# A change to a kernel

A Trainium2 kernel in Tile. Each change is traced through the code before it is run; then its result is given, and at the end why.

## The inputs

From the reference program:

~~~python
D_MODEL = 1024
BATCH = 1
SEQ = 128
DEPTH = 2
DEC_BATCH = 1
DEC_SEQ = 256
PAST_LEN = 128
GRID_W = 64
HEAD_DIM = 64
BRANCH_W = D_MODEL // 2
GLA_HEADS = 4
GLA_DV = BRANCH_W // GLA_HEADS
GLA_DK = GLA_DV // 2
GLA_LOWRANK = 16
GLA_TAU = 16.0
GLA_CHUNK = 32
SWA_Q_HEADS = BRANCH_W // HEAD_DIM
SWA_KV_HEADS = 2
SWA_GROUP = SWA_Q_HEADS // SWA_KV_HEADS
SWA_WINDOW = 128
SWA_BLOCK = 128
NA_HEADS = BRANCH_W // HEAD_DIM
NA_ROWS = 8
NA_COLS = 16
MLP_HIDDEN = 4 * D_MODEL
ROPE_BASE = 10000.0
EPS = 1e-6
Q_BLOCK = 128
SPLIT_SIZES = (
    GLA_HEADS * GLA_DK, GLA_HEADS * GLA_DK, GLA_HEADS * GLA_DV, GLA_HEADS * GLA_DV,
    GLA_LOWRANK, GLA_LOWRANK,
    SWA_Q_HEADS * HEAD_DIM, SWA_KV_HEADS * HEAD_DIM, SWA_KV_HEADS * HEAD_DIM,
    NA_HEADS * HEAD_DIM, NA_HEADS * HEAD_DIM, NA_HEADS * HEAD_DIM,
    D_MODEL, D_MODEL, D_MODEL,
)
IN_W = sum(SPLIT_SIZES)
kernel_name = "hybrid_prefix_diffusion_trunk_step"
~~~

The reference program's inputs, by name, type and shape:

~~~text
x_prompt: float32 [1, 128, 1024]
x_sample: float32 [1, 256, 1024]
state_gla: float32 [1, 2, 2, 4, 64, 128]
cache_swa_k: float32 [1, 2, 128, 2, 64]
cache_swa_v: float32 [1, 2, 128, 2, 64]
cache_na_k: float32 [1, 2, 128, 8, 64]
cache_na_v: float32 [1, 2, 128, 8, 64]
c: float32 [1, 1024]
c_ctx: float32 [1024]
w_mod: float32 [2, 1024, 6144]
b_mod: float32 [2, 6144]
norm1: float32 [2, 1024]
norm2: float32 [2, 1024]
w_in: float32 [2, 1024, 6944]
w_a2_f: float32 [2, 16, 256]
b_a_f: float32 [2, 256]
w_a2_b: float32 [2, 16, 256]
b_a_b: float32 [2, 256]
gla_onorm: float32 [2, 128]
qn_swa: float32 [2, 64]
kn_swa: float32 [2, 64]
sink_swa: float32 [2, 8]
qn_na: float32 [2, 64]
kn_na: float32 [2, 64]
rpb_na: float32 [2, 8, 15, 31]
w_pa: float32 [2, 512, 1024]
w_pb: float32 [2, 512, 1024]
w_pc: float32 [2, 512, 1024]
w_o: float32 [2, 1024, 1024]
w_fc1: float32 [2, 1024, 4096]
w_fc2: float32 [2, 4096, 1024]
~~~

## The kernel

This version passes the check below. Parts that the changes do not touch are left out, as marked.

~~~python
from contextlib import ExitStack
import numpy as np
import concourse.bass as bass
import concourse.tile as tile
from concourse import mybir
from concourse._compat import with_exitstack
F32 = mybir.dt.float32
F32R = mybir.dt.float32r
U8 = mybir.dt.uint8
I32 = mybir.dt.int32
AF = mybir.ActivationFunctionType
ALU = mybir.AluOpType
AX = mybir.AxisListType
D = 1024
KT = 8
T = 384
DEPTH = 2
HID = 4096
EPS = 1e-6
BIG = 1.0e30
LEVELS = (64, 32, 16, 8, 4, 2, 1)
OFF = dict(aq=0, ak=256, av=512, ar=1024, al=1536, bq=1568, bk=2080, bv=2208, cq=2336, ck=2848, cv=3360)
GOFF = dict(a=3872, b=4896, c=5920)
CONDS = ((0, slice(0, 128)), (1, slice(128, 384)))
_PAR = [("c", 16)]
# ... lines 26 to 28 left out
PAR = {}
# ... lines 30 to 33 left out
NPAR = _o
@with_exitstack
def trunk_kernel(ctx: ExitStack, tc: tile.TileContext, A: dict):
    nc = tc.nc
    PSUM = bass.MemoryType.PSUM
    pers = ctx.enter_context(tc.tile_pool(name="pers", bufs=1))
    wpool = ctx.enter_context(tc.tile_pool(name="wpool", bufs=3))
    small = ctx.enter_context(tc.tile_pool(name="small", bufs=4))
    npool = ctx.enter_context(tc.tile_pool(name="npool", bufs=1))
    pmm = ctx.enter_context(tc.tile_pool(name="pmm", bufs=4, space=PSUM))
    pbx = ctx.enter_context(tc.tile_pool(name="pbx", bufs=3, space=PSUM))
    pmd = ctx.enter_context(tc.tile_pool(name="pmd", bufs=1, space=PSUM))
    dram = ctx.enter_context(tc.tile_pool(name="dram", bufs=1, space=bass.MemoryType.DRAM))
    def act(out, in_, func=AF.Copy, **kw):
        nc.scalar.activation(out=out, in_=in_, func=func, **kw)
    def tt(out, a, b, op):
        nc.vector.tensor_tensor(out=out, in0=a, in1=b, op=op)
    def stt(out, a, s, b, op0, op1):
        nc.vector.scalar_tensor_tensor(out=out, in0=a, scalar=s, in1=b, op0=op0, op1=op1)
    def ts(out, a, s1, op0, s2=None, op1=None):
        if op1 is None:
            nc.vector.tensor_scalar(out, a, s1, None, op0=op0)
        else:
            nc.vector.tensor_scalar(out, a, s1, s2, op0=op0, op1=op1)
    def mm(out, lhsT, rhs, start=True, stop=True):
        nc.tensor.matmul(out, lhsT, rhs, start=start, stop=stop)
    def mid(ap, n):
        p, m = ap.shape
        return ap.rearrange("p (o m) -> p o m", o=1).to_broadcast([p, n, m])
    def last(ap, n):
        p, m = ap.shape
        return ap.rearrange("p (m o) -> p m o", o=1).to_broadcast([p, m, n])
    def load(name, shape, dt=F32):
        t = pers.tile(shape, dt, name=name)
        nc.sync.dma_start(out=t, in_=A[name])
        return t
    par = load("par", [128, NPAR])
    ident = load("ident", [128, 128])
    def P(n):
        return par[:, PAR[n]]
    xt = {}
    def alloc_x(ct):
        return pers.tile([128, T], F32, tag=f"x{ct}", name=f"x{ct}")
    xdram = dram.tile([D, T], F32, name="xdram")
    def load_x(ct, src):
        xt[ct] = alloc_x(ct)
        nc.sync.dma_start(out=xt[ct], in_=src[ct * 128:(ct + 1) * 128, :])
    for ct in range(KT):
        load_x(ct, A["x"])
    ones = pers.tile([128, 256], F32, name="ones")
    nc.vector.memset(ones, 1.0)
    sT = pers.tile([128, KT, 32], F32, name="sT")
    nc.gpsimd.memset(sT, 0.0)
    th = small.tile([128, 16], F32, tag="s16", name="th")
# ... lines 88 to 90 left out
    consts = {}
    def late_consts():
        consts["swam"] = load("swam", [128, 2, T])
        for name, shape in (("lvl", [128, len(LEVELS) * 128]), ("colok", [128, 64])):
            r = wpool.tile([128, 1024], F32, tag="raw", name="mraw", bufs=NRAW)[:, :shape[1]]
            nc.sync.dma_start(out=r, in_=A[name])
            consts[name] = pers.tile(shape, U8, name=name)
# ... lines 98 to 101 left out
        for i in range(2):
            t_ = pers.tile([128, 640], F32, name=f"tb{i}")
# ... lines 104 to 106 left out
    def rstd(ss, n, inv):
        xe = small.tile([128, 16], F32, tag="rx", name="rx")[:, :n]
        y = small.tile([128, 16], F32, tag="ry", name="ry")[:, :n]
        t = small.tile([128, 16], F32, tag="rt", name="rt")[:, :n]
        ts(xe, ss, inv, ALU.mult, EPS, ALU.add)
        ts(y.bitcast(I32), xe.bitcast(I32), -0.5, ALU.mult, 1597463007.0, ALU.add)
        ts(xe, xe, -0.5, ALU.mult)
        for _ in range(3):
            tt(t, y, y, ALU.mult)
            tt(t, t, xe, ALU.mult)
            stt(y, t, 1.5, y, ALU.add, ALU.mult)
        return y
    class Unit:
        alloc = None
        pre = None
        def __init__(self, srcs, comp, split=True, needs=()):
            self.srcs, self.comp, self.split, self.needs = srcs, comp, split, needs
        def load(self):
            if self.alloc:
                self.raw = self.alloc()
            else:
                self.raw = wpool.tile([128, 1024], F32, tag="raw", name="raw", bufs=NRAW)
            for dst, src in self.srcs:
                nc.sync.dma_start(out=dst(self.raw), in_=src)
        def cut(self):
            if not self.split:
                return
            self.hi = wpool.tile([128, 1024], F32R, tag="whi", name="whi", bufs=NHI)
            self.lo = wpool.tile([128, 1024], F32R, tag="wlo", name="wlo", bufs=NHI)
            n = self.n
            act(self.hi[:, :n], self.raw[:, :n])
            tt(self.lo[:, :n], self.raw[:, :n], self.hi[:, :n], ALU.subtract)
    units = []
    def add_unit(srcs, comp, n=1024, split=True, needs=()):
        u = Unit(srcs, comp, split, needs)
        u.n = n
        units.append(u)
    modcol = [pers.tile([128, 48, 2], F32, name=f"modcol{l}") for l in range(DEPTH)]
    a1 = [pers.tile([128, KT, 2], F32, name=f"a1_{l}") for l in range(DEPTH)]
    a2 = [pers.tile([128, KT, 2], F32, name=f"a2_{l}") for l in range(DEPTH)]
    g1 = [pers.tile([128, KT, 2], F32, name=f"g1_{l}") for l in range(DEPTH)]
    mdst = {}
    def mod_cols(l, acc, n, pt, dst, bias):
        for i in range(n):
            nc.tensor.transpose(pt[:, i, :], acc[:, i * 128:(i + 1) * 128], ident)
        v = pt.rearrange("p n (j r) -> p n r j", j=4)[:, :, 0:2, :]
        nc.vector.tensor_reduce(out=dst, in_=v, axis=AX.X, op=ALU.add)
        tt(dst, dst, last(bias, 2), ALU.add)
    def mod_units(l, cc, acc_alloc, raw_alloc=None):
        w = A["w_mod"][l].rearrange("(k p) n -> p k n", p=128)
        out = []
        for u in range(4):
            def comp(un, u=u):
                if u == 0:
                    mdst["ps"] = pmd.tile([128, 512], F32, tag="md", name="md")
# ... lines 162 to 166 left out
                if u == 3:
                    acc = acc_alloc()
                    act(acc, ps)
                    pc = pbx.tile([128, 4, 128], F32, tag="bx", name="pc")
# ... lines 171 to 183 left out
    def mod_first(kt, raws, acc_alloc):
        w = A["w_mod"][0].rearrange("(k p) n -> p k n", p=128)
        class U:
            needs, n, pre = (), 0, None
            def load(self):
                self.raw = []
                for s_ in range(2):
                    r = raws(s_)
                    nc.sync.dma_start(out=r, in_=w[:, :, s_ * D + kt * 128:s_ * D + kt * 128 + 128])
                    self.raw.append(r)
            def cut(self):
                pass
            def comp(self, _):
                ps = pmd.tile([128, 4, 128], F32, tag="md", name="md")
                for s_ in range(2):
                    for k in range(KT):
                        j = k % 4
                        mm(ps[32 * j:32 * j + 32, s_, :], sT[:, k, :], self.raw[s_][:, k, :], k < 4, k >= 4)
                acc = acc_alloc()[:, 0:256]
                act(acc, ps[:, 0:2, :].rearrange("p s n -> p (s n)"))
                m = modcol[0][:, 0:16, :].rearrange("p (s k) c -> p k s c", s=2)[:, kt]
                mod_cols(0, acc, 2, ps[:, 2:4, :], m, P("bm0")[:, 0:16].rearrange("p (s k) -> p k s", s=2)[:, kt])
                stt(a1[0][:, kt, :], m[:, 1, :], 1.0, P("n10")[:, kt:kt + 1].to_broadcast([128, 2]), ALU.add, ALU.mult)
        return U()
    nst = {}
    def norm_acc(ct):
        sq = npool.tile([128, T], F32, tag="nsq", name="nsq", bufs=2)
        act(sq, xt[ct], AF.Square)
        if ct == 0:
            nst["acc"] = npool.tile([128, T], F32, tag="nacc", name="nacc", bufs=1)
# ... lines 214 to 216 left out
        if ct < KT - 2:
            return
        src = nst["acc"] if ct == KT - 2 else sq
        ps = pbx.tile([128, 4], F32, tag="bx", name="nss")
        for t in range(3):
            mm(ps[:, t:t + 1], src[:, t * 128:(t + 1) * 128], ones[:, 0:1])
        if ct == KT - 2:
            nst["ss"] = small.tile([128, 4], F32, tag="nss", name="nsum", bufs=1)
            ts(nst["ss"][:, 0:3], ps[:, 0:3], 1.0 / D, ALU.mult, EPS, ALU.add)
        else:
            nst["ps"] = ps
    hs = {}
    def norm_head():
        n = small.tile([128, 16], F32, tag="nch", name="nch", bufs=1)
# ... lines 231 to 234 left out
        for _ in range(3):
            for c in range(3):
                c1 = slice(c, c + 1)
                stt(t[:, c1], y[:, c1], xh[:, c1], y[:, c1], ALU.mult, ALU.mult)
            stt(y, t, 1.5, y, ALU.add, ALU.mult)
        pr = pbx.tile([128, T], F32, tag="bx", name="nrs")
        for c in range(3):
            mm(pr[:, c * 128:(c + 1) * 128], y[:, c:c + 1].to_broadcast([128, 128]), ident)
        rs = npool.tile([128, T], F32, tag="nacc", name="nrb", bufs=1)
        act(rs, pr)
        nst["pr"], nst["rs"] = pr, rs
        hs["hh"] = pers.tile([128, KT, T], F32R, tag="hh", name="hh")
        hs["hl"] = pers.tile([128, KT, T], F32R, tag="hl", name="hl")
    def norm_kt(kt, sc, sh, halloc):
        hh, hl = hs["hh"][:, kt, :], hs["hl"][:, kt, :]
        u = npool.tile([128, T], F32, tag="nsq", name="nu", bufs=2)
        tt(u, xt[kt], nst["pr"] if kt == 0 else nst["rs"], ALU.mult)
        h = halloc()
        for c, s_ in CONDS:
            act(hh[:, s_], u[:, s_], AF.Identity, scale=sc[:, kt, c:c + 1], bias=sh[:, kt, c:c + 1])
            ts(h[:, s_], u[:, s_], sc[:, kt, c:c + 1], ALU.mult, sh[:, kt, c:c + 1], ALU.add)
        tt(hl, h, hh, ALU.subtract)
    tasks = []
    done = set()
    def spawn(name, gen):
        tasks.append((name, gen))
    def step(width=2):
        for name, gen in tasks[:width]:
            try:
                with tc.high_priority(offset=HP):
                    next(gen)
            except StopIteration:
                tasks.remove((name, gen))
                done.add(name)
    def drain(names):
        n = 0
        while not all(x in done for x in names):
            step()
            n += 1
            assert n < 100000
    def run(us, rate, la_load=4, la_cut=2):
        n = len(us)
        for i in range(-la_load, n):
            if i + la_load < n:
                us[i + la_load].load()
            if 0 <= i + la_cut < n and i + la_cut >= 0:
                us[i + la_cut].cut()
            if i >= 0:
                u = us[i]
                if u.needs:
                    drain(u.needs)
                if u.pre:
                    u.pre()
                u.comp(u)
                for _ in range(rate(i) if callable(rate) else rate):
                    step()
    def feat_units(w, c0, nk, xin, evac, first_needs=(), nc_=2):
        out = []
        stt_ = {}
        kk = 8 // nc_
        nu = nk // kk
        wid = 128 * nc_
        for u in range(nu):
            def comp(un, u=u):
                hh, hl = xin()
                for c in range(nc_):
                    if u == 0:
                        stt_[c] = pmm.tile([128, T], F32, tag="mm", name="mmf")
                    ps = stt_[c]
                    for i in range(kk):
                        kt = kk * u + i
                        a = i * wid + c * 128
                        wh, wl = un.hi[:, a:a + 128], un.lo[:, a:a + 128]
                        mm(ps, wh, hh(kt), kt == 0, False)
                        mm(ps, wh, hl(kt), False, False)
                        mm(ps, wl, hh(kt), False, kt == nk - 1)
                    if u == nu - 1:
                        evac(c, ps)
            src = w[u * kk * 128:(u + 1) * kk * 128, c0:c0 + wid].rearrange("(k p) n -> p k n", p=128)
            un = Unit([(lambda r: r.rearrange("p (k n) -> p k n", k=kk), src)], comp,
                      needs=first_needs if u == 0 else ())
            un.n = 1024
            out.append(un)
        return out
    def tok_units(l, pieces, evac):
# ... lines 320 to 323 left out
        for u in range(4):
            def comp(un, u=u):
                for t in range(3):
                    if u == 0:
                        stt_[t] = pmm.tile([128, 512], F32, tag="mm", name="mmt")
# ... lines 329 to 349 left out
    def h_in():
        hh, hl = hs["hh"], hs["hl"]
        return (lambda k: hh[:, k, :]), (lambda k: hl[:, k, :])
    def x_update(l, ct, ps, gate):
        for c, s in CONDS:
            stt(xt[ct][:, s], ps[:, s], gate[:, ct, c:c + 1], xt[ct][:, s], ALU.mult, ALU.add)
    def mixer(l, mp):
        M = {}
        us = []
        def mt(shape, tag, bufs, name, dt=F32):
            return mp.tile(shape, dt, tag=tag, name=name, bufs=bufs)
        def t2(name, n=512):
            return mt([128, 512], "t2", 4, name)[:, :n]
        def t3(name):
            return mt([128, 770], "t3", 6, name)
        def w25(name):
            return mt([128, 640], "w25", 4, name)
        def bx(shape, name):
            return pbx.tile(shape, F32, tag="bx", name=name)
# ... lines 369 to 382 left out
        def new_oT(m):
            M["oTh" + m] = mt([128, 4, T], "oTh", 2, "oTh", F32R)
            M["oTl" + m] = mt([128, 4, T], "oTl", 2, "oTl", F32R)
        def prep():
            kctx = t2("kctx", 128)
            nc.sync.dma_start(out=kctx, in_=A["cache_swa_k"][0, l].rearrange("t h d -> t (h d)"))
            nc.sync.dma_start(out=M["vB"][:, 3, :], in_=A["cache_swa_v"][0, l].rearrange("t h d -> t (h d)"))
            kc2 = t2("kc2")
            nc.sync.dma_start(out=kc2, in_=A["cache_na_k"][0, l].rearrange("t h d -> t (h d)"))
            nc.sync.dma_start(out=M["vC"][:, 3, :], in_=A["cache_na_v"][0, l].rearrange("t h d -> t (h d)"))
            rope = consts["rope"]
            tq = M["tq"]
            ts(M["gq"], P(f"qs{l}"), 0.125, ALU.mult)
            ts(M["gc"], P(f"qc{l}"), 0.125, ALU.mult)
            ts(M["on"], P(f"on{l}"), 0.5, ALU.mult)
            for i, (g, s) in enumerate(((P(f"qs{l}"), 0.125), (P(f"ks{l}"), 1.0))):
                gv = g.rearrange("p (a h e) -> p a h e", a=2, h=2)
                for t in range(2):
                    stt(tq[:, 2 * i, t, :], rope[:, 0, t, :], s, g, ALU.mult, ALU.mult)
                    sv = rope[:, 1, t, :].rearrange("p (a h e) -> p a h e", a=2, h=2)
                    ov = tq[:, 2 * i + 1, t, :].rearrange("p (a h e) -> p a h e", a=2, h=2)
                    for h in range(2):
                        stt(ov[:, :, h, :], sv[:, :, h, :], s, gv[:, :, 1 - h, :], ALU.mult, ALU.mult)
            yield
            ps = bx([128, 128], "pk")
            nc.tensor.transpose(ps, kctx, ident)
            act(M["kTB"][:, 384:512], ps)
            ps = bx([128, 4, 128], "pk")
            for j in range(4):
                nc.tensor.transpose(ps[:, j, :], kc2[:, j * 128:(j + 1) * 128], ident)
            act(M["kTC"][:, :, 128:256], ps)
            nc.vector.tensor_copy(M["kTC"][:, :, 512:640], M["kTC"][:, :, 128:256])
            yield
        def b_norm(t):
            a = qk[t]
            sq = t3("sq")[:, :640]
            act(sq, a, AF.Square)
            ss = small.tile([128, 16], F32, tag="ss", name="ss")
            nc.vector.tensor_reduce(out=ss[:, 0:10], in_=sq.rearrange("p (h d) -> p h d", d=64), axis=AX.X, op=ALU.add)
            yield
            y = rstd(ss[:, 0:10], 10, 1.0 / 64)
            a3 = a.rearrange("p (h d) -> p h d", d=64)
            tt(a3, a3, last(y, 64), ALU.mult)
            yield
            if t == 0:
                o = t3("bo")[:, :640]
                tt(o[:, :512].rearrange("p (j t d) -> p t j d", j=4, t=2), a[:, :512].rearrange("p (t j d) -> p t j d", t=2, j=4),
                   M["gq"].rearrange("p (o q d) -> p o q d", o=1, q=1).to_broadcast([128, 2, 4, 64]), ALU.mult)
                tt(o[:, 512:].rearrange("p (h d) -> p h d", d=64), a3[:, 8:10, :], mid(P(f"ks{l}"), 2), ALU.mult)
                nc.gpsimd.dma_start(out=A["o_swa_k"][l], in_=o[:, 512:])
                a = o
            else:
                o1, o2 = t3("o1")[:, :640], t3("o2")[:, :640]
                for i, (c0, nh) in enumerate(((0, 8), (512, 2))):
                    av = a[:, c0:c0 + nh * 64]
                    tC, tS = M["tq"][:, 2 * i, t - 1, :], M["tq"][:, 2 * i + 1, t - 1, :]
                    tt(o1[:, c0:c0 + nh * 64].rearrange("p (h d) -> p h d", d=64), av.rearrange("p (h d) -> p h d", d=64),
                       mid(tC, nh), ALU.mult)
                    a5 = av.rearrange("p (n a h e) -> p n a h e", a=2, h=2, e=16)
                    o5 = o2[:, c0:c0 + nh * 64].rearrange("p (n a h e) -> p n a h e", a=2, h=2, e=16)
                    s4 = tS.rearrange("p (o a h e) -> p o a h e", o=1, a=2, h=2)
                    for h in range(2):
                        tt(o5[:, :, :, h, :], a5[:, :, :, 1 - h, :], s4[:, :, :, h, :].to_broadcast([128, nh, 2, 16]), ALU.mult)
                v = "p (t j d) -> p t j d"
                tt(a[:, :512].rearrange("p (j t d) -> p t j d", j=4, t=2), o1[:, :512].rearrange(v, t=2, j=4),
                   o2[:, :512].rearrange(v, t=2, j=4), ALU.add)
                tt(a[:, 512:], o1[:, 512:], o2[:, 512:], ALU.add)
            yield
            ps = bx([128, 4, 128], "pq")
            for j in range(4):
                nc.tensor.transpose(ps[:, j, :], a[:, j * 128:(j + 1) * 128], ident)
            act(M["qTB"][:, :, t * 128:(t + 1) * 128], ps)
            ps = bx([128, 128], "pk")
            nc.tensor.transpose(ps, a[:, 512:], ident)
            act(M["kTB"][:, t * 128:(t + 1) * 128], ps)
            yield
        def c_norm(t, z, isk):
            ss = small.tile([128, 16], F32, tag="ss", name="ss")
            sq = t2("csq")
            act(sq, z, AF.Square)
            nc.vector.tensor_reduce(out=ss[:, 0:8], in_=sq.rearrange("p (h d) -> p h d", d=64), axis=AX.X, op=ALU.add)
            yield
            y = rstd(ss[:, 0:8], 8, 1.0 / 64)
            z3 = z.rearrange("p (h d) -> p h d", d=64)
            tt(z3, z3, last(y, 64), ALU.mult)
            yield
            if isk and t == 0:
                kn = t2("kn")
                tt(kn.rearrange("p (h d) -> p h d", d=64), z3, mid(P(f"kr{l}"), 8), ALU.mult)
                nc.gpsimd.dma_start(out=A["o_na_k"][l], in_=kn)
            c0 = (0, 256, 384)[t]
            dst, g = (M["kTC"][:, :, c0:c0 + 128], P(f"kc{l}")) if isk else (M["qTC"][:, :, t * 128:(t + 1) * 128], M["gc"])
            ps = bx([128, 4, 128], "pq")
            for j in range(4):
                nc.tensor.transpose(ps[:, j, :], z[:, j * 128:(j + 1) * 128], ident)
            act(dst, ps, AF.Identity, scale=g)
            yield
        def attn_prompt(m):
            qT = M["qT" + m]
            for half in range(2):
                r = slice(64 * half, 64 * half + 64)
                ps = bx([128, 4, 128], "sp")
                for j in range(4):
                    kk = M["kTB"][r, 0:128] if m == "B" else M["kTC"][r, j, 0:128]
                    mm(ps[:, j, :], qT[r, j, 0:128], kk)
                mx = small.tile([128, 8], F32, tag="mx", name="mx")
                nc.vector.tensor_reduce(out=mx[:, 0:4], in_=ps, axis=AX.X, op=ALU.max)
                if m == "B":
                    sk = P(f"sink{l}")[:, 4 * half:4 * half + 4]
                    tt(mx[:, 0:4], mx[:, 0:4], sk, ALU.max)
                ts(mx[:, 4:8], mx[:, 0:4], -1.0, ALU.mult)
                pr = t2("pr")
                pr3 = pr.rearrange("p (j k) -> p j k", j=4)
                dn = small.tile([128, 8], F32, tag="dn", name="dn")
                for j in range(4):
                    act(pr3[:, j, :], ps[:, j, :], AF.Exp, bias=mx[:, 4 + j:5 + j], accum_out=dn[:, j:j + 1])
                if m == "B":
                    tt(dn[:, 4:8], sk, mx[:, 0:4], ALU.subtract)
                    act(dn[:, 4:8], dn[:, 4:8], AF.Exp)
                    tt(dn[:, 0:4], dn[:, 0:4], dn[:, 4:8], ALU.add)
                yield
                nc.vector.reciprocal(dn[:, 0:4], dn[:, 0:4])
                tt(pr3, pr3, last(dn[:, 0:4], 128), ALU.mult)
                pp = bx([128, 4, 128], "pp")
                for j in range(4):
                    nc.tensor.transpose(pp[:, j, :], pr3[:, j, :], ident)
                pT = t2("pT").rearrange("p (j k) -> p j k", j=4)
                act(pT, pp)
                yield
                po = bx([128, 4, 128], "po")
                for j in range(4):
                    v = M["vB"][:, 0, r] if m == "B" else M["vC"][:, 0, (2 * j + half) * 64:(2 * j + half) * 64 + 64]
                    mm(po[r, j, :], v, pT[:, j, :])
                act(M["oTh" + m][r, :, 0:128], po[r])
                tt(M["oTl" + m][r, :, 0:128], po[r], M["oTh" + m][r, :, 0:128], ALU.subtract)
                yield
        def attn_pair(m, j):
            qT = M["qT" + m]
            pv = []
            for half in range(2):
                r = slice(64 * half, 64 * half + 64)
                h = j + 4 * half if m == "B" else 2 * j + half
                if m == "C":
                    stg = t2("stg", 384)
                    rp = A["rpb"]
                    for pr in range(2):
                        nc.sync.dma_start(
                            out=stg[64 * pr:64 * pr + 64, :].rearrange("p (j c) -> p j c", j=6),
                            in_=bass.AP(tensor=rp.tensor,
                                        offset=rp.offset + l * 64 * 3720 + h * 465 + (5 - pr) * 31 + 15,
                                        ap=[[3719, 64], [31, 6], [1, 64]]))
                    tb = consts["tb"][h % 2]
                    nc.vector.copy_predicated(out=tb[:, 128:512].rearrange("p (j c) -> p j c", j=6),
                                              mask=mid(consts["colok"], 6),
                                              data=stg.rearrange("p (j c) -> p j c", j=6))
                sc = t3("sc").rearrange("p (t k) -> p t k", t=2)
                mx = small.tile([128, 4], F32, tag="mx2", name="mx2")
                dn = small.tile([128, 2], F32, tag="dn2", name="dn2")
                for t in range(2):
                    ps = bx([128, T], "ps")
                    q = qT[r, j, 128 + 128 * t:256 + 128 * t]
                    if m == "B":
                        mm(ps, q, M["kTB"][r, 128:512])
                        nc.vector.tensor_tensor_reduce(
                            out=sc[:, t, 0:T], in0=ps, in1=consts["swam"][:, t, :], scale=1.0,
                            scalar=P(f"sink{l}")[:, h:h + 1], op0=ALU.add, op1=ALU.max, accum_out=mx[:, t:t + 1])
                    else:
                        o = 256 - 128 * t
                        mm(ps, q, M["kTC"][r, j, o:o + T])
                        o = 256 - 256 * t
                        nc.vector.tensor_tensor_reduce(
                            out=sc[:, t, 0:T], in0=ps, in1=tb[:, o:o + T], scale=1.0,
                            scalar=-3.0e38, op0=ALU.add, op1=ALU.max, accum_out=mx[:, t:t + 1])
                yield
                n = T
                if m == "B":
                    n = T + 1
                    nc.vector.tensor_copy(sc[:, :, T:T + 1], P(f"sink{l}")[:, h:h + 1].to_broadcast([128, 2]).rearrange("p (t o) -> p t o", o=1))
                ts(mx[:, 2:4], mx[:, 0:2], -1.0, ALU.mult)
                for t in range(2):
                    act(sc[:, t, 0:n], sc[:, t, 0:n], AF.Exp, bias=mx[:, 2 + t:3 + t], accum_out=dn[:, t:t + 1])
                nc.vector.reciprocal(dn, dn)
                for t in range(2):
                    ts(sc[:, t, 0:T], sc[:, t, 0:T], dn[:, t:t + 1], ALU.mult)
                yield
                pT = t3("pT")[:, :768].rearrange("p (c q) -> p c q", c=3)
                for t in range(2):
                    pp = bx([128, 3, 128], "pp")
                    for c in range(3):
                        s = c if (m == "B" or t == 0) else (c + 2) % 3
                        nc.tensor.transpose(pp[:, s, :], sc[:, t, c * 128:(c + 1) * 128], ident)
                    act(pT[:, :, t * 128:(t + 1) * 128], pp)
                pv.append((r, 64 * half if m == "B" else 64 * h, pT))
                yield
            po = bx([128, 256], "po")
            for c in range(3):
                for r, o, pT in pv:
# ... lines 580 to 583 left out
        def gla_pre():
            ps = bx([32, T], "pal")
            for t in range(3):
                nc.tensor.transpose(ps[:, t * 128:(t + 1) * 128], M["al"][:, t, :], ident)
# ... lines 588 to 592 left out
            FP = mt([128, 2, 2, T], "qTB", 1, "FP")
            e = []
            for d in range(2):
                e.append(t3("e")[:, :768].rearrange("p (a t) -> p a t", a=2))
                for p in range(2):
                    ps = bx([128, T], "pz")
                    i = 2 * d + p
                    mm(ps, wa2[:, i * 128:(i + 1) * 128], alT)
                    b = P(f"ba{l}")[:, i:i + 1]
                    act(e[d][:, p, :], ps, AF.Abs, bias=b)
                    ts(FP[:, d, p, :], ps, b, ALU.add, 0.0, ALU.min)
                    yield
            for d in range(2):
                act(e[d], e[d], AF.Exp, scale=-1.0)
            for d in range(2):
                act(e[d], e[d], AF.Ln, bias=1.0)
            yield
            tot = mt([128, 2], "tot", 1, "tot")
            for d in range(2):
                tt(e[d], FP[:, d], e[d], ALU.subtract)
                for p in range(2):
                    L = e[d][:, p, :]
                    F = FP[:, d, p, :]
                    for c0, n in ((0, 128), (128, 256)):
                        if d == 0:
                            nc.vector.tensor_tensor_scan(F[:, c0:c0 + n], ones[:, 0:n], L[:, c0:c0 + n], 0.0, op0=ALU.mult, op1=ALU.add)
                        else:
                            nc.vector.memset(F[:, c0:c0 + 1], 0.0)
                            nc.vector.tensor_tensor_scan(F[:, c0 + 1:c0 + n], ones[:, 0:n - 1], L[:, c0:c0 + n - 1], 0.0, op0=ALU.mult, op1=ALU.add)
                    if d == 1:
                        tt(tot[:, p:p + 1], F[:, T - 1:T], L[:, T - 1:T], ALU.add)
                yield
            M["FP"], M["tot"] = FP, tot
        def gla_main():
            qa, ka = M["aqk"][:, 0:2, :], M["aqk"][:, 2:4, :]
            FP = M["FP"]
            S0 = mt([128, 2, 4, 128], "vC", 1, "S0")
            nc.vector.memset(S0, 0.0)
            for d in range(2):
                for hp in range(2):
                    nc.sync.dma_start(
                        out=S0[64 * hp:64 * hp + 64, d].rearrange("d (g h) v -> h d g v", h=2)[hp],
                        in_=A["state_gla"][0, l, d].rearrange("(g h) d v -> h d g v", h=2)[hp])
            As5 = mt([128, 5, 2, 2, 128], "kTC", 1, "As")
            As = [As5[:, i] for i in range(3)]
            def products(Q, K, t, put, c0=0, s=None):
                s = t if s is None else s
                for hp in range(2):
                    ps = bx([128, 2, 128], "pA")
                    r = slice(64 * hp, 64 * hp + 64)
                    for g in range(2):
                        mm(ps[:, g, :], K[r, g, s * 128 - c0:s * 128 - c0 + 128], Q[r, g, t * 128 - c0:t * 128 - c0 + 128])
                    put(hp, ps)
            for t in range(3):
                products(qa, ka, t, lambda hp, ps: act(As[t][:, hp], ps, AF.Copy, scale=2.0))
                yield
            def decay(b):
                E = []
                nb = 768 // (2 * b)
                for d in range(2):
                    v = FP[:, d, :, :].rearrange("p a (n w) -> p (a n) w", w=2 * b)
                    ref = v[:, :, b - 1 + d:b + d].to_broadcast([128, nb, 2 * b])
                    dv = t3("dd")[:, :768].rearrange("p (n w) -> p n w", w=2 * b)
                    tt(dv, v, ref, ALU.subtract)
                    act(dv[:, :, 0:b], dv[:, :, 0:b], AF.Exp, scale=-1.0 / 16)
                    act(dv[:, :, b:], dv[:, :, b:], AF.Exp, scale=1.0 / 16)
                    E.append(dv)
                return E
            E = decay(LEVELS[0])
            yield
            for li, b in enumerate(LEVELS):
                Q, K = t3("Q")[:, :768], t3("K")[:, :768]
                Qv, Kv = (z.rearrange("p (n w) -> p n w", w=2 * b) for z in (Q, K))
                qv, kv = (z.rearrange("p a (n w) -> p (a n) w", w=2 * b) for z in (qa, ka))
                h1, h2 = slice(0, b), slice(b, 2 * b)
                tt(Qv[:, :, h2], qv[:, :, h2], E[0][:, :, h2], ALU.mult)
                tt(Qv[:, :, h1], qv[:, :, h1], E[1][:, :, h1], ALU.mult)
# ... lines 670 to 672 left out
                if li + 1 < len(LEVELS):
                    E = decay(LEVELS[li + 1])
                yield
                for t in range(3):
                    products(Q3, K3, t, lambda hp, ps: nc.vector.copy_predicated(
                        out=As[t][:, hp], mask=mid(consts["lvl"][:, li, :], 2), data=ps))
                    yield
            E = []
            for d in range(2):
                dd = t3("dd")[:, :512].rearrange("p (a t) -> p a t", a=2)
                v = FP[:, d, :, 128:T]
                tt(dd, v, v[:, :, 127 + d:128 + d].to_broadcast([128, 2, 256]), ALU.subtract)
                act(dd[:, :, 0:128], dd[:, :, 0:128], AF.Exp, scale=-1.0 / 16)
                act(dd[:, :, 128:], dd[:, :, 128:], AF.Exp, scale=1.0 / 16)
                E.append(dd)
            yield
            Q, K = (t3("Q")[:, :512].rearrange("p (a t) -> p a t", a=2) for _ in range(2))
# ... lines 690 to 701 left out
            QS = []
            for d in range(2):
# ... lines 704 to 706 left out
                else:
                    tb_ = small.tile([128, 2], F32, tag="tots", name="tots")
# ... lines 709 to 714 left out
            KS = t3("ks")[:, :512].rearrange("p (d a t) -> p d a t", d=2, a=2)
            fb = small.tile([128, 2], F32, tag="tots", name="fb")
# ... lines 717 to 742 left out
            for t in range(3):
                po = bx([128, 4, 128], "poA")
                for h in range(4):
                    hv = slice(h * 128, (h + 1) * 128)
                    mm(po[:, h, :], As[t][:, h % 2, h // 2, :], M["vA"][:, t, hv], True, t == 0)
                    if t:
                        c = slice((t - 1) * 128, t * 128)
                        mm(po[:, h, :], Ax[t][:, h % 2, h // 2, :], M["vA"][:, 3 - t, hv], False, False)
                        mm(po[:, h, :], QS[0][:, h // 2, c], S0[:, 0, h, :], False, False)
                        mm(po[:, h, :], QS[1][:, h // 2, c], S0[:, 1, h, :], False, True)
                sq = t2("osq")
                sq3 = sq.rearrange("p (h v) -> p h v", h=4)
                act(sq3, po, AF.Square)
                ss = small.tile([128, 16], F32, tag="ss", name="ss")
                nc.vector.tensor_reduce(out=ss[:, 0:4], in_=sq3, axis=AX.X, op=ALU.add)
                y = rstd(ss[:, 0:4], 4, 1.0 / 128)
                o = t2("on")
# ... lines 760 to 762 left out
                yield
                ps = bx([128, 4, 128], "poT")
                for h in range(4):
                    nc.tensor.transpose(ps[:, h, :], o[:, h * 128:(h + 1) * 128], ident)
                c = slice(t * 128, (t + 1) * 128)
                act(M["oThA"][:, :, c], ps, AF.Identity, scale=M["on"])
                stt(M["oTlA"][:, :, c], ps, M["on"], M["oThA"][:, :, c], ALU.mult, ALU.subtract)
                yield
        def after(names, gen):
            while not all(n in done for n in names):
                yield
            yield from gen
        N = lambda s: f"{s}.{l}"
        def ev_c0(t, ps):
            act(M["al"][:, t, :], ps[:, 0:32])
            nc.vector.tensor_copy(qk[t][:, 512:640], ps[:, 32:160])
            nc.vector.tensor_copy(M["vB"][:, t, :], ps[:, 160:288])
            if t == 0:
                nc.gpsimd.dma_start(out=A["o_swa_v"][l], in_=M["vB"][:, 0, :])
                spawn(N("prep"), prep())
            spawn(N(f"bn{t}"), b_norm(t))
            if t == 2:
                new_oT("B")
                spawn(N("aBp"), after([N("bn0"), N("prep")], attn_prompt("B")))
                for j in range(4):
                    spawn(N(f"aB{j}"), after([N(f"bn{i}") for i in range(3)] + [N("prep")], attn_pair("B", j)))
        def ev_cq(t, ps):
            if t == 0:
                drain([N(f"bn{i}") for i in range(3)])
            q = w25("cq")[:, :512]
            act(q, ps)
            spawn(N(f"cq{t}"), c_norm(t, q, False))
        def ev_ck(t, ps):
            if t == 0:
                drain([N(f"cq{i}") for i in range(3)])
            k = w25("ck")[:, :512]
            nc.vector.tensor_copy(k, ps)
            spawn(N(f"ck{t}"), c_norm(t, k, True))
        def ev_cv(t, ps):
            act(M["vC"][:, t, :], ps)
            if t == 0:
                nc.gpsimd.dma_start(out=A["o_na_v"][l], in_=M["vC"][:, 0, :])
            if t == 2:
                new_oT("C")
                spawn(N("aCp"), after([N("ck0")], attn_prompt("C")))
                for j in range(4):
                    spawn(N(f"aC{j}"), after([N(f"ck{i}") for i in range(3)], attn_pair("C", j)))
                spawn(N("gpre"), after([N("aBp")] + [N(f"aB{j}") for j in range(4)], gla_pre()))
        M["sr"] = {}
        def ev_ar(t, ps):
            s = t2("srt")
            act(s, ps, AF.Tanh, scale=0.5)
            M["sr"][t] = w25("sr")[:, :512]
            stt(M["sr"][t], s, 1.0, ps, ALU.add, ALU.mult)
        def ev_aqk(i, ps):
            if i == 0:
                M["aqk"] = mt([128, 4, T], "aqk", 1, "aqk")
            act(M["aqk"][:, i, :], ps, AF.Copy, scale=0.125 if i < 2 else 1.0)
        fps = {}
        for kt in range(KT):
            def comp(un, kt=kt):
                if kt == 0:
                    for c in range(4):
                        fps[c] = pmm.tile([128, T], F32, tag="mm", name="mmf")
                    for t in range(3):
                        fps[4 + t] = bx([128, 512], "mmt")
                hh, hl = hs["hh"][:, kt, :], hs["hl"][:, kt, :]
                for c in range(4):
                    wh, wl = un.hi[:, c * 128:(c + 1) * 128], un.lo[:, c * 128:(c + 1) * 128]
                    mm(fps[c], wh, hh, kt == 0, False)
                    mm(fps[c], wl, hh, False, False)
                    mm(fps[c], wh, hl, False, kt == KT - 1)
                    if kt == KT - 1:
                        ev_aqk(c, fps[c])
                for t in range(3):
                    c = slice(t * 128, (t + 1) * 128)
                    ps = fps[4 + t]
                    wh, wl = un.hi[:, 512:1024], un.lo[:, 512:1024]
                    mm(ps, hh[:, c], wh, kt == 0, False)
                    mm(ps, hh[:, c], wl, False, False)
                    mm(ps, hl[:, c], wh, False, kt == KT - 1)
                    if kt == KT - 1:
# ... lines 845 to 856 left out
        def ev_av(t, ps):
            act(M["vA"][:, t, :], ps)
        us += tok_units(l, [(OFF["av"], 512)], ev_av)
        def ev_ar2(t, ps):
            ev_ar(t, ps)
            if t == 2:
                spawn(N("gmain"), after([N("gpre"), N("aCp")] + [N(f"aC{j}") for j in range(4)], gla_main()))
# ... lines 864 to 868 left out
        def o_in(m):
            def f():
                hh, hl = M["oTh" + m.upper()], M["oTl" + m.upper()]
                return (lambda k: hh[:, k, :]), (lambda k: hl[:, k, :])
            return f
        def ev_gate(cp):
            def f(c, ps):
                thr[2 * cp + c] = mt([128, T], "thr", 2, "thr")
                act(thr[2 * cp + c], ps, AF.Tanh, scale=0.5)
            return f
# ... lines 879 to 906 left out
        def m_in():
            def g(i):
                return lambda k: mh["lo" if k < 4 else "hi"][i][:, k % 4, :]
            return g(0), g(1)
        def ev_o(cp):
            def f(c, ps):
                ct = 2 * cp + c
                x_update(l, ct, ps, g1[l])
                norm_acc(ct)
            return f
# ... lines 917 to 919 left out
    def mlp(l, fp):
        h2 = {}
        us = []
        def ev1(hp):
            def f(c, ps):
                if not h2:
                    h2["h"] = fp.tile([128, 32, T], F32R, tag="h2h", name="h2h", bufs=1)
                    h2["l"] = fp.tile([128, 32, T], F32R, tag="h2l", name="h2l", bufs=1)
                i = 2 * hp + c
                r = fp.tile([128, T], F32, tag="rl", name="rl", bufs=2)
                act(r, ps, AF.Relu)
                tt(r, r, r, ALU.mult)
                act(h2["h"][:, i, :], r)
                tt(h2["l"][:, i, :], r, h2["h"][:, i, :], ALU.subtract)
            return f
        def h2_in():
            return (lambda k: h2["h"][:, k, :]), (lambda k: h2["l"][:, k, :])
        def ev2(cp):
            def f(c, ps):
                ct = 2 * cp + c
                x_update(l, ct, ps, modcol[l][:, 40:48, :])
                if l == DEPTH - 1:
                    nc.gpsimd.dma_start(out=A["o_y"][ct * 128:(ct + 1) * 128, :], in_=xt[ct])
                else:
                    nc.gpsimd.dma_start(out=xdram[ct * 128:(ct + 1) * 128, :], in_=xt[ct])
                    norm_acc(ct)
            return f
        us += feat_units(A["w_fc1"][l], 0, KT, h_in, ev1(0), nc_=4)
        for u, un in enumerate(us):
            def pre(u=u):
                if u == 0:
                    norm_head()
                for kt in (2 * u, 2 * u + 1):
                    norm_kt(kt, a2[l], modcol[l][:, 24:32, :],
                            lambda: fp.tile([128, T], F32, tag="rl", name="nh", bufs=2))
            un.pre = pre
        for hp in range(2, 16):
# ... lines 957 to 960 left out
    def weave(us, extra, start, every):
        out = []
        extra = list(extra)
        for i, u in enumerate(us):
            out.append(u)
            if i >= start and (i - start) % every == 0 and extra:
                out.append(extra.pop(0))
        return out + extra
    import contextlib
    sched = tc.manual_schedule() if MANUAL else contextlib.nullcontext()
    with sched:
        for ct in range(KT):
            norm_acc(ct)
        for l in range(DEPTH):
            with tc.tile_pool(name=f"mix{l}", bufs=1) as mp:
                us = mixer(l, mp)
                if l == 0:
                    n = [0]
                    def raws(s_):
                        tag, b_, w_ = (("oTh", 2, 1536), ("oTl", 2, 1536), ("kTC", 1, 2560), ("vC", 1, 2048))[(0, 1, 0, 1, 2, 3)[n[0] % 6]]
                        n[0] += 1
                        return mp.tile([128, w_], F32, tag=tag, name="mraw", bufs=b_)[:, :1024].rearrange("p (k n) -> p k n", k=KT)
                    def acc():
                        return mp.tile([128, 512], F32, tag="t2", name="macc", bufs=4)
# ... lines 985 to 990 left out
                    def start():
                        norm_head()
                        pre0()
                        late_consts()
# ... lines 995 to 998 left out
                    us = mix + weave(us, ex, 2, 2)
                else:
                    norm_head()
                run(us, RATE)
            with tc.tile_pool(name=f"mlp{l}", bufs=1) as fp:
                us = mlp(l, fp)
                if l + 1 < DEPTH:
                    ex = []
                    for cc in range(12):
                        ex += mod_units(l + 1, cc, lambda: fp.tile([128, 512], F32, tag="macc", name="macc", bufs=1),
                                        lambda: fp.tile([128, 1024], F32, tag="mraw", name="mraw", bufs=2))
                    us = weave(us, ex, 4, 1)
                run(us, 0)
HP = 100
MANUAL = False
NRAW = 3
NHI = 3
RATE = 3
def _consts():
    f = np.float32
    i = np.arange(128)
    swam = np.zeros((128, 2, 384), f)
    swam[:, 0, 128:256] = np.where(i[None, :] <= i[:, None], 0, -BIG)
    swam[:, 1, 0:128] = np.where(i[None, :] >= i[:, None], 0, -BIG)
    lvl = np.zeros((128, len(LEVELS), 128), f)
    for k, b in enumerate(LEVELS):
        blk = i // (2 * b)
        half = (i // b) % 2
        lvl[:, k, :] = (blk[:, None] == blk[None, :]) & (half[:, None] != half[None, :])
    cq = i % 64
    cs = np.clip(cq - 8, 0, 48)
    ck = np.arange(64)
    colok = ((ck[None, :] >= cs[:, None]) & (ck[None, :] < cs[:, None] + 16)).astype(f)
    n = np.arange(256)
    inv = (f(10000.0) ** (-np.arange(16, dtype=f) / f(16))).astype(f)
    ar = (n // 64).astype(f)[:, None] * inv[None, :]
    ac = (n % 64).astype(f)[:, None] * inv[None, :]
    cos = np.concatenate([np.cos(ar), np.cos(ar), np.cos(ac), np.cos(ac)], 1)
    sin = np.concatenate([-np.sin(ar), np.sin(ar), -np.sin(ac), np.sin(ac)], 1)
    rope = np.stack([cos, sin]).reshape(2, 2, 128, 64).transpose(2, 0, 1, 3).astype(f)
    return dict(ident=np.eye(128, dtype=f), swam=swam, lvl=lvl.reshape(128, -1), colok=colok, rope=rope)
def _layout(inputs):
    f = np.float32
# ... lines 1042 to 1045 left out
    def col(v):
        return v.reshape(-1, 128).T
    par[:, PAR["c"]] = np.stack([col(g["c_ctx"]), col(g["c"][0])], -1).reshape(128, 16)
    wa2 = np.zeros((DEPTH, 32, 512), f)
    for l in range(DEPTH):
# ... lines 1051 to 1053 left out
        par[:, PAR[f"bm{l}"]] = col(g["b_mod"][l])
        par[:, PAR[f"on{l}"]] = g["gla_onorm"][l][:, None]
        par[:, PAR[f"qc{l}"]] = np.tile(g["qn_na"][l], 2)[:, None]
        par[:, PAR[f"kc{l}"]] = np.tile(g["kn_na"][l], 2)[:, None]
        par[:, PAR[f"sink{l}"]] = g["sink_swa"][l][None, :]
        par[:, PAR[f"qs{l}"]] = g["qn_swa"][l][None, :]
        par[:, PAR[f"ks{l}"]] = g["kn_swa"][l][None, :]
# ... lines 1061 to 1070 left out
_OUTS = dict(o_y=(D, T), o_state=(DEPTH, 2, 4, 64, 128), o_swa_k=(DEPTH, 128, 128), o_swa_v=(DEPTH, 128, 128),
             o_na_k=(DEPTH, 128, 512), o_na_v=(DEPTH, 128, 512))
def _results(r):
    y = r["o_y"].T
    return (np.ascontiguousarray(y[None, :128]), np.ascontiguousarray(y[None, 128:]),
            r["o_state"][None],
            r["o_swa_k"].reshape(1, DEPTH, 128, 2, 64), r["o_swa_v"].reshape(1, DEPTH, 128, 2, 64),
            r["o_na_k"].reshape(1, DEPTH, 128, 8, 64), r["o_na_v"].reshape(1, DEPTH, 128, 8, 64))
def kernel(**inputs):
# ... lines 1080 to 1085 left out
    for k, a in _layout(inputs).items():
        arrays[f"in_{k}_dram"] = a
        aps[k] = nc.dram_tensor(f"in_{k}_dram", a.shape, _mybir.dt.from_np(a.dtype), kind="ExternalInput").ap()
    for k, s in _OUTS.items():
        aps[k] = nc.dram_tensor(f"out_{k}_dram", s, F32, kind="ExternalOutput").ap()
# ... lines 1091 to 1095 left out
~~~

## The check

Each version is built for the chip and then run in the instruction-level simulator with its race detector on. The run must end, and the outputs must be finite and agree with the reference within bounds. A version can fail by a data race, a semaphore race, a deadlock, NaN or inf, wrong values, a read of memory that it has not written, or a refusal by the build. The simulator fills memory that was never written with NaN and refuses most reads of bytes that still belong to an earlier tile. Tile gives a tile its slot at its first write; tiles of one tag take their slots in the order in which the code first writes them, while other ready work may be reordered; a deadlock over slots is found when the kernel is built.

## Change 1, to the kernel above

~~~diff
--- before.py
+++ after.py
@@ -256,10 +256,18 @@
         tt(hl, h, hh, ALU.subtract)
     tasks = []
     done = set()
-    def spawn(name, gen):
-        tasks.append((name, gen))
-    def step(width=2):
-        for name, gen in tasks[:width]:
+    fronts = set()
+    def spawn(name, gen, front=False):
+        if front:
+            k = 0
+            while k < len(tasks) and tasks[k][0] in fronts:
+                k += 1
+            tasks.insert(k, (name, gen))
+            fronts.add(name)
+        else:
+            tasks.append((name, gen))
+    def step(width=None):
+        for name, gen in tasks[:width or WIDTH]:
             try:
                 with tc.high_priority(offset=HP):
                     next(gen)
@@ -276,9 +284,11 @@
         n = len(us)
         for i in range(-la_load, n):
             if i + la_load < n:
-                us[i + la_load].load()
+                with tc.high_priority(offset=HL):
+                    us[i + la_load].load()
             if 0 <= i + la_cut < n and i + la_cut >= 0:
-                us[i + la_cut].cut()
+                with tc.high_priority(offset=HC):
+                    us[i + la_cut].cut()
             if i >= 0:
                 u = us[i]
                 if u.needs:
@@ -780,7 +790,7 @@
             if t == 0:
                 nc.gpsimd.dma_start(out=A["o_swa_v"][l], in_=M["vB"][:, 0, :])
                 spawn(N("prep"), prep())
-            spawn(N(f"bn{t}"), b_norm(t))
+            spawn(N(f"bn{t}"), b_norm(t), front=FRONT)
             if t == 2:
                 new_oT("B")
                 spawn(N("aBp"), after([N("bn0"), N("prep")], attn_prompt("B")))
@@ -791,13 +801,13 @@
                 drain([N(f"bn{i}") for i in range(3)])
             q = w25("cq")[:, :512]
             act(q, ps)
-            spawn(N(f"cq{t}"), c_norm(t, q, False))
+            spawn(N(f"cq{t}"), c_norm(t, q, False), front=FRONT)
         def ev_ck(t, ps):
             if t == 0:
                 drain([N(f"cq{i}") for i in range(3)])
             k = w25("ck")[:, :512]
             nc.vector.tensor_copy(k, ps)
-            spawn(N(f"ck{t}"), c_norm(t, k, True))
+            spawn(N(f"ck{t}"), c_norm(t, k, True), front=FRONT)
         def ev_cv(t, ps):
             act(M["vC"][:, t, :], ps)
             if t == 0:
@@ -1009,11 +1019,15 @@
                                         lambda: fp.tile([128, 1024], F32, tag="mraw", name="mraw", bufs=2))
                     us = weave(us, ex, 4, 1)
                 run(us, 0)
-HP = 100
+HP = 0
+FRONT = True
+WIDTH = 3
+HC = 0
+HL = 0
 MANUAL = False
 NRAW = 3
 NHI = 3
-RATE = 3
+RATE = 2
 def _consts():
     f = np.float32
     i = np.arange(128)
~~~

### Trace

1. The diff, hunk by hunk.
 - `spawn` gains `front`: a front task is inserted after the leading run of tasks whose names are in `fronts`, ahead of everything else. `step` takes `tasks[:width or WIDTH]`. This touches only the emission order of generators.
 - `run` wraps `load()` and `cut()` in `tc.high_priority` with `HL` and `HC`. It touches tags by priority only, `raw`, `whi` and `wlo` among them.
 - `b_norm` tasks are spawned with `front=FRONT`.
 - Both `c_norm` spawns (`cq`, `ck`) get the same argument.
 - Constants: `HP` goes from 100 to 0, `FRONT=True`, `WIDTH=3`, `HC=HL=0`, `RATE` from 3 to 2. No shape, pool or bank changes.

2. Names and list handling. `FRONT`, `WIDTH`, `HC` and `HL` are module globals read at call time, so each is bound before use. `step` iterates over a slice copy, so `tasks.remove((name, gen))` inside the loop is safe. No printed generator calls `spawn` or `step`, so the list is not altered during `next(gen)`. This closes.

3. Priorities. `HC` and `HL` are zero, and `HP` is now zero, so the task generators lose their lift. Priority only picks among ready instructions; dependences still come from the traced access history. No order of two accesses to the same bytes rests on priority. This closes.

4. Slots in `t3` (6 buffers) with three `attn_pair` generators in lockstep, as a question: can they fill the tag with tiles that wait on later ones?
 - Round 1 creates three `sc`; round 3 creates three `pT` as the `sc` are read out; round 4 creates three more `sc`. Six are then live: three `pT` of half 0 and three `sc` of half 1.
 - Round 6 asks for a seventh, the `pT` of half 1 of the first pair. Its first write is `act(pT[:, :, t * 128:(t + 1) * 128], pp)` at `t = 0`.
 - The matching `sc` is freed by the `nc.tensor.transpose` calls of both `t`. These write two `pp` tiles of `bx` (3 buffers) and do not read `pT`, so they can run before that `act`. The `sc` slot returns and the `pT` takes it.
 - The same holds with `gla_pre` beside two pairs: its two `e` tiles need no later `t3` tile in the printed lines. Its left-out lines are not judged.
 - No cycle follows from these lines.

5. Smaller tags. `mx2`, `dn2`, `ss`, `rx`, `ry` and `rt` have four buffers each. Three active generators hold at most three `ss` across a yield, and none needs a later `ss` for its release. This closes.

6. Order of the queue after `ev_c0`, by hand. The first hunk must be tested against what `b_norm` reads. `ev_c0(0)` runs `spawn(N("prep"), prep())`, which appends, giving `[prep]`. Then `spawn(N("bn0"), ..., front=True)` finds `tasks[0][0]` is `prep.l`, not in `fronts`, so `k = 0` and the list is `[bn0, prep]`. `ev_c0(1)` passes `bn0` and inserts at 1: `[bn0, bn1, prep]`. `ev_c0(2)` gives `[bn0, bn1, bn2, prep]`, then appends `aBp` and `aB0` to `aB3`. Before the change the list was `[prep, bn0, bn1, bn2, ...]`.
 The evacuation loop in `tok_units` is partly left out. Steps are printed only in `run`, after `u.comp(u)`, and in `drain`. If the three evacuations fall in one `comp`, as the `for t in range(3)` loop there suggests, no step falls between them. If they did not, the finding below would need a recount.

7. What `bn` reads from `prep`. The third segment of `b_norm(0)` reads `M["gq"].rearrange(...)` as an operand of `tt`. The third segment of `b_norm(1)` and `b_norm(2)` reads `tC, tS = M["tq"][:, 2 * i, t - 1, :], M["tq"][:, 2 * i + 1, t - 1, :]`. The printed writers are in the first segment of `prep`: `ts(M["gq"], P(f"qs{l}"), 0.125, ALU.mult)` and the `stt(tq[:, 2 * i, t, :], ...)` and `stt(ov[:, :, h, :], ...)` loops. Question: is that first segment emitted before those reads?

8. Steps with `WIDTH = 3`, from `[bn0, bn1, bn2, prep, aBp, ...]`.
 - Step 1 takes `bn0, bn1, bn2`: each squares and reduces, then yields. `prep` is fourth and is not touched.
 - Step 2 takes the same three: `rstd` and the scaling of `a3`.
 - Step 3 takes the same three: `bn0` emits the `tt` on `M["gq"]`, and `bn1` and `bn2` emit the `tt` on `M["tq"]`. `prep` has not had one `next`.
 - Step 4 emits the transposes; each generator yields at its end.
 - Step 5 ends all three by `StopIteration`. Only step 6 reaches `prep`, whose first segment then writes `gq` and `tq`.
 `drain([N(f"bn{i}") ...])` in `ev_cq` uses the same `step()`, so it also never reaches `prep` before the three `bn` end.
 Under the old order, step 1 took `prep` and `bn0`, so the writes came well before.

9. Could an earlier task or another writer save it? Any older non-front task sits behind the `bn` tasks, since the insertion stops at the first name outside `fronts`; leftover fronts would only push `prep` further back. Each layer makes a new `M`, so layer 0 starts with fresh `gq` and `tq`. Their creation is among the left-out lines of `mixer`; the only printed writes are in `prep`. Nothing printed fills them earlier.

10. What such a read means. Dependences follow the traced order: at the time of the `tt` no write of `gq` or `tq` exists, so the read waits on none, and the later `prep` write would be held behind it. The read takes bytes that no instruction has put there for that tile. The slot is given at the first write, which comes after the read, so the build might instead find read and write waiting on each other; the plain fault is the read of an unwritten tile.

11. Remaining places. `c_norm` reads `M["gc"]`, also written in `prep`. `cq` tasks are front too, so `prep` could again fall behind them if it had not ended when they are spawned. `attn_prompt("B")` and `attn_pair("B", j)` keep `after([... N("prep")])`, and `prep` stands ahead of them, so those reads of `kTB` stay covered. `aCp` and `aC` wait only on `ck`, but `prep` is ahead of them in the list.

12. Weighing. The slot counts close. The reordering of `prep` behind `bn0` to `bn2` makes the reads of `M["gq"]` and `M["tq"]` come before their only printed writes, and this follows from the queue order, not from timing. It is met first in layer 0, at the third step after `ev_c0`. The forecast is a failure by a read of memory not yet written, with a build-time deadlock over the unplaced tile as the less likely form.

Verdict before the run: it reads memory that it has not written, or goes out of bounds (chance of passing: 4 in 100).

### Result

The version read memory that it had not written, or went out of bounds.

~~~text
RuntimeError: Attempt to read data for sbuf tensor gq_161 (id: 46) accessed memory that's uninitialized
~~~

## Trying a fix

Steps 6 to 8 of the trace found this fault: `gq_161` (id 46) is the tile `M["gq"]`, read in the third segment of `bn0` before `prep` writes it. `prep` must stand ahead in the front run; that also covers `M["tq"]` and the `M["gc"]` of step 11.

~~~diff
--- before.py
+++ after.py
@@ -790,5 +790,5 @@
             if t == 0:
                 nc.gpsimd.dma_start(out=A["o_swa_v"][l], in_=M["vB"][:, 0, :])
-                spawn(N("prep"), prep())
+                spawn(N("prep"), prep(), front=FRONT)
             spawn(N(f"bn{t}"), b_norm(t), front=FRONT)
             if t == 2:
~~~

The queue becomes `[prep, bn0, bn1, bn2, ...]`, so step 1 emits the writes of `gq`, `gc` and `tq`, and `bn0` reads `gq` only at step 3. Later `cq` and `ck` tasks cannot pass `prep`, whose name is in `fronts`. `prep` holds at most two of four `t2` tiles and one `bx` tile at a time. The remaining risk is a slot deadlock under `WIDTH = 3` in left-out lines; a pass is the likelier outcome. Chance of passing: 83 in 100.

The patched version passed the check.

The pass fits the queue order `[prep, bn0, bn1, bn2, ...]`, which the run does not print; the patched version was not run on a chip. The patch cures the fault. It gives up the lockstep of the three norms: `bn2` starts only at step 4. "one `bx` tile at a time" is false: the second segment of `prep` makes two, `bx([128, 128], "pk")` and `bx([128, 4, 128], "pk")`. `aCp` and `aC` could also name `prep` in `after`.

## Why change 1 failed

Tile takes dependences from the order in which accesses are traced, so a read traced before any write of its tile waits on no write. Before the change, `tasks.append((name, gen))` kept spawn order: `prep` stood first and its first segment was traced in the first step.

A chip would be harmed by the code's own order: old SBUF bytes would scale the prompt queries of the SWA branch (not run).

The trace in hindsight. The trace's forecast was right. Steps 6 to 8 decided it, and the recount agrees.

Step 6 rested on left-out lines for the three evacuations falling in one `comp`, and said so. The first run shows that the read does come before the write. It also settles the doubt of step 10: the build found no deadlock, and the simulator met the unwritten read.

The possible second fault in step 11, `gc`, stays unproven: it depends on how many steps run before `ev_cq` spawns its tasks, which left-out lines help decide. In the patched version `prep` ends before the `bn` tasks that `ev_cq` drains, so it has ended when the `cq` tasks are spawned, and that order is safe too.

To carry over. When a change lets some generators jump a queue that is stepped with a fixed width, list the tiles that each promoted generator reads and check that the segment that writes each tile is still traced before the segment that reads it. A count of the steps can show this, and a drain of the writer before the readers are spawned, or an `after` guard with the writer still within the stepped width, can ensure it.
